# A change to a kernel

A Trainium2 kernel in raw Bass. Each change is traced through the code before it is run; then its result is given, and at the end why.

## The inputs

From the reference program:

~~~python
D_MODEL = 1024
BATCH = 1
SEQ = 256
DEPTH = 2
CTX_LEN = 256
GRID_W = 64
N_EVEN = (DEPTH + 1) // 2
N_ODD = DEPTH // 2
N_MOD = 9
D_FF = 2816
EPS = 1e-6
DA_HEADS = 4
DA_HD = 64
DA_VD = 2 * DA_HD
ML_HEADS = 4
ML_QK = 64
ML_V = 128
ML_CONV = 3
GLA_HEADS = 4
GLA_K = 128
GLA_V = 256
GLA_RANK = 16
GLA_TAU = 16.0
CHUNK = 64
Q_BLOCK = 128
ROPE_BASE = 10000.0
ROPE_AXIS = DA_HD // 2
EVEN_SPLITS = (DA_HEADS * 2 * DA_HD, DA_HEADS * 2 * DA_HD, DA_HEADS * DA_VD,
               2 * ML_HEADS * ML_QK, ML_HEADS * ML_V, ML_HEADS * ML_V, 4 * ML_HEADS)
EVEN_IN = sum(EVEN_SPLITS)
ODD_SPLITS = (GLA_HEADS * GLA_K, GLA_HEADS * GLA_K, GLA_HEADS * GLA_V, GLA_HEADS * GLA_V, 2 * GLA_RANK)
ODD_IN = sum(ODD_SPLITS)
_first_inputs = first_inputs
_narrow_inputs = first_inputs
N_MIXERS = 3
ROPE_THETA = 10000.0
LN_EPS = 1e-5
RMS_EPS = 1e-6
D_FF_2 = 4 * D_MODEL
MLA_HEADS = 8
MLA_Q_RANK = 512
MLA_KV_RANK = 256
MLA_NOPE = 128
MLA_ROPE = 64
MLA_V = 128
NA_HEADS = 16
def setup_inputs(seed=0):
    out = dict(first_inputs(seed))
    for name, value in second_inputs(seed + 1).items():
        if name != "x":
            out[name + "_2"] = value
    return out
def setup_inputs(seed=0):
    import zlib
    import numpy as np
    out = dict(_drawn_inputs(seed))
    spreads = {}
    factors = {'mlstm_conv_b': 3.464,
     'mlstm_norm_g': 3.177,
     'mla_q_norm_2': 8.0,
     'mla_kv_norm_2': 8.0,
     'na_b_qkv_2': 8.0,
     'na_rpb_2': 8.0}
    for name, (base, spread) in spreads.items():
        noise = np.random.default_rng([zlib.crc32(name.encode()), seed]).standard_normal(out[name].shape)
        drawn = base * np.exp(spread * noise) if base else spread * noise
        out[name] = jnp.asarray(drawn.astype(out[name].dtype))
    for name, factor in factors.items():
        out[name] = (out[name] * factor).astype(out[name].dtype)
    return out
~~~

## The kernel

This version passes the check below. Parts that the changes do not touch are left out, as marked.

~~~python
import math
from contextlib import ExitStack
import numpy as np
import concourse.bass as bass
from concourse import mybir
from concourse.alu_op_type import AluOpType as ALU
F32 = mybir.dt.float32
F32R = mybir.dt.float32r
BF16 = mybir.dt.bfloat16
ACT = mybir.ActivationFunctionType
AX = mybir.AxisListType
P = 128
D = 1024
DT = D // P
NC_TOK = 256
NX_TOK = 256
T = NC_TOK + NX_TOK
TT = T // P
GRID_W = 64
# ... lines 20 to 25 left out
SLOTS, LAG = 7, 2
ADA_SLOTS = 6
HD = 64
# ... lines 29 to 34 left out
GLA_CHUNK = 64
def constant_table():
    parts, at, n = [], {}, 0
# ... lines 38 to 42 left out
        at[name] = (n, n + a.shape[1])
# ... lines 44 to 70 left out
def columns(v):
    return np.asarray(v).reshape(-1, P).T
# ... lines 73 to 76 left out
    at, n = {}, 0
    for name, w in SMALL:
        at[name] = (n, n + w)
# ... lines 80 to 96 left out
    return np.ascontiguousarray(np.concatenate([parts[n] for n, _ in SMALL], 1))
# ... lines 98 to 110 left out
    n_up, out, at, done = len(up) // len(down), [], 0, 0
# ... lines 112 to 126 left out
def weight_stream(a):
# ... lines 128 to 146 left out
    uq = f("mla_w_uq_2")[0].reshape(512, 8, 192)
    nope, out["mla_pe"] = slabs(uq[..., :P].reshape(512, -1), 4), slabs(uq[..., P:].reshape(512, -1), 4)
    out["mla_uq0"], out["mla_uq2"] = nope[:2], nope[2:]
    ukv = f("mla_w_ukv_2")[0].reshape(256, 8, 2, P).transpose(0, 2, 1, 3).reshape(256, -1)
    out["mla_uk0"], out["mla_uk1"], out["mla_v0"], out["mla_v1"] = slabs(ukv, 2).reshape(4, 1, P, SLAB)
    out["mla_out"] = half_slabs(f("mla_w_o_2")[0], (0, 1))
    qkv = f("na_w_qkv_2")[0]
    q, v = slabs(qkv[:, :D], 8), slabs(qkv[:, 2 * D:], 2)
    out["na_k"], out["na_q"], out["na_q5"] = slabs(qkv[:, D:2 * D], 8), q[:5], q[5:]
    out["na_v0"], out["na_v1"] = v[:4], v[4:]
# ... lines 157 to 169 stand in the diff
    out["gla_gate"] = gate
    carry = np.ones(T, np.float32)
    carry[0] = 0.0
    carry[NC_TOK::GLA_CHUNK] = 0.0
    out["gla_carry"] = np.tile(carry, (P, 1))
    out["na_rpb"] = np.ascontiguousarray(np.asarray(a["na_rpb_2"])[0][:, ::-1, ::-1])
    out["na_bv"] = np.ascontiguousarray(np.broadcast_to(np.asarray(a["na_b_qkv_2"])[0, 2 * D:], (P, D)))
    out["tokens"] = np.ascontiguousarray(x)
    out["ctx_2"] = np.ascontiguousarray(feature_major(np.asarray(a["ctx_2"])[0]))
# ... lines 179 to 186 left out
CTX_PART, LAT_PART, BOTH = 0, 1, 2
COLS = (CTX, LAT, slice(0, T))
STREAMS_OF = ((0,), (1,), (0, 1))
FFN = {
# ... lines 191 to 197 left out
ADA_GROUP = 12
# ... lines 199 to 207 left out
PLAIN = {
# ... lines 209 to 213 left out
LAYER_NORMS = {"ln00": ("mla_out", 0, 0), "ln01": ("mlp0", 0, 1), "ln10": ("na_out", 1, 0), "ln11": ("mlp1", 1, 1)}
NORM_AFTER = {"ffn00": "n01", "even_out": "n02", "ffn01": "n10", "ffn10": "n11", "odd_out": "n12", "ffn11": "final",
# ... lines 216 to 221 left out
OUTS = {"even_out": BOTH, "odd_out": LAT_PART, "mla_out": BOTH, "na_out": LAT_PART}
# ... lines 223 to 269 left out
}
H_LAST_FIRST = {"mla_y": (4, SLAB0["mla_uq2"] + 1)}
def part_of(stage):
    return FFN[stage][3] if stage in FFN else OUTS[stage]
def bank_cols(p, s):
# ... lines 275 to 281 stand in the diff
    for turn in turns(n, names, more):
        yield from turn
def turns(n, names, more=lambda u: ()):
    rest = []
# ... lines 286 to 296 left out
        yield [r.pop(0) for r in rest if r]
# ... lines 298 to 300 left out
        for lane in lanes:
# ... lines 302 to 314 left out
        self.first, self.n, self.i = first, n, -1
# ... lines 316 to 330 left out
    bank, n = ring.next(), SIZES[f][c]
# ... lines 332 to 336 left out
def ffn_pieces(f, ring, head, tail):
    p, sizes, per = FFN[f][3], SIZES[f], n_up(f)
    first = [[piece for h in range(head // per) for piece in up_pieces(f, h, part, ring)] for part in (0, 1)]
    body = []
    for c, n in enumerate(sizes):
        for h in range(ups_at(f, c), ups_at(f, c + 1)):
            if h >= head // per:
                body += up_pieces(f, h, p, ring)
        last = c == len(sizes) - 1
        for k in range(DT - tail if last else DT):
# ... lines 347 to 359 stand in the diff
                yield "mods", first + (at - 1) // ADA_GROUP * ADA_GROUP, (at - 1) % ADA_GROUP + 1
        yield from piece[cut:]
def out_piece(name, k, half, p, ring):
    bank = ring.next()
# ... lines 364 to 367 left out
    squares = [(square_step(name), NORM_AFTER[name], k, s) for s in STREAMS_OF[p]] if final else []
    return [("out", name, k, half, p, bank), ("add", name, (name, k, half), k, p, bank), *done, *squares]
def out_pieces(name, ring, tail):
    body = [out_piece(name, k, 0, OUTS[name], ring) for k in range(DT - tail)]
    return body, [[out_piece(name, k, 0, part, ring) for k in range(DT - tail, DT)] for part in (0, 1)]
# ... lines 373 to 377 left out
    bank = ring.next()
# ... lines 379 to 381 left out
    first = [[fm_piece(name, j, part, ring) for j in range(head)] for part in (0, 1)]
    return first, [fm_piece(name, j, parts[j], ring) for j in range(head, len(places))]
# ... lines 384 to 395 left out
    first = SLAB0[name] + TM[name][3].index(g) * k_slabs
    for tt in range(TT):
        half, t = divmod(tt, 2)
        bank = ring.next()
        banks = (None, bank) if t else (bank, None)
        for at in range(0, k_slabs, n):
# ... lines 402 to 411 left out
    return [[("sum", tag, p), ("mean", tag, p)], *in_groups(tiles, (4, 5))]
# ... lines 413 to 421 left out
    for turn, first in units:
# ... lines 423 to 425 left out
        yield from (step for step in piece if step[0] in PRODUCTS)
# ... lines 427 to 431 left out
        yield [s for s in turn if s[0] != name], [s for s in turn if s[0] == name]
# ... lines 433 to 448 left out
    for j, at in enumerate((12, 13, 17)):
# ... lines 450 to 486 left out
    first = Ring(0, 4)
# ... lines 488 to 493 left out
    yield from beside([(step, []) for step in steps[:21]], pieces)
    yield from beside([(step, []) for step in steps[21:]], outs)
# ... lines 496 to 506 left out
        bank = ring.next()
# ... lines 508 to 510 left out
        bank = ring.next()
# ... lines 512 to 524 left out
def mla_steps(down, ring):
    square, add = (lambda tag, k: ("small_square", tag, k)), (lambda tag, k: ("small_sum", tag, k))
# ... lines 527 to 560 left out
        units[2 * t - 1][0].append(("na_bias", t))
    units[11][0].extend(("na_put", k) for k in range(4))
    yield from beside(units, pieces)
    yield from flat(pieces)
def order():
# ... lines 566 to 598 stand in the diff
    head, _ = fm_pieces("even_mqk", ring, 4)
    yield "ml_masks",
    yield from weave(head[0], ada_norm_groups("n01", 1))
    yield "gates", "even_out"
    yield from flat(head[1])
# ... lines 604 to 606 left out
    yield "cond", "ffn01", 0
    yield "scales", "n02"
    yield from flat(tail_c)
    yield from weave(tail_l, ada_norm_groups("n02", 0))
    head, body, (tail_c, tail_l) = ffn_pieces("ffn01", ring, 4, 4)
# ... lines 612 to 619 left out
    head, body, (tail_c, tail_l) = ffn_pieces("ffn10", ring, 4, 4)
# ... lines 621 to 629 left out
    head, _ = fm_pieces("odd_k", ring, 4)
# ... lines 631 to 641 left out
    _, body, _ = ffn_pieces("ffn11", ring, 0, 0)
# ... lines 643 to 645 left out
    head, body = fm_pieces("mla_down", ring, 5)
    yield from weave(head[0][:1], [[("sum", "final", 1), ("mean", "final", 1)], [("final_norm",)], plain_tiles("p00", 1)])
# ... lines 648 to 657 left out
    head, body, (tail_c, tail_l) = ffn_pieces("mlp0", ring, 5, 5)
# ... lines 659 to 666 left out
    head, body = fm_pieces("na_k", ring, 5)
# ... lines 668 to 681 left out
    _, body, _ = ffn_pieces("mlp1", ring, 0, 0)
# ... lines 683 to 685 left out
def schedule():
    for step in order():
        if step[0] == "done":
            if step[1] + SLOTS < N_SLABS:
                yield "fetch", step[1] + SLOTS
            if step[1] + SLOTS - LAG < N_SLABS:
                yield "split", step[1] + SLOTS - LAG
        else:
            yield step
class Signal:
# ... lines 696 to 706 stand in the diff
    "conv_act", "conv_dve", "conv_out", "out_gate", "maxed", "exped", "turn_copy", "recip", "first_scaled", "combined",
    "weigh_copy", "ml_masked", "ml_weighted", "ml_den", "even_mean", "even_root", "even_rstd",
    "even_scaled", "even_normed", "swish", "decay_act", "decay_dve", "decay_pool", "factor_act", "factor_dve",
    "factor_pool", "keys_copy", "inner_masked", "state_dve", "gla_copy", "gla_scaled", "gla_normed", "mla_scaled",
    "uq_out", "uk_out", "weights", "na_bias", "na_biased",
# ... lines 712 to 717 left out
class Lane:
    def __init__(self, m, engine):
        self.m, self.do, self.passed = m, engine, {}
    def wait_ge(self, name, key):
        if self.m.counting:
            return
        signal = self.m.signals[name]
        value = signal.at[key]
        if self.passed.get(name, 0) < value:
            self.passed[name] = value
            self.do.wait_ge(signal.sem, value)
    def mark(self, name, *keys, step=1):
        signal = self.m.signals[name]
        signal.value += step
        if self.m.counting:
            for key in keys:
                signal.at[key] = signal.value
        return signal.sem, step
class Model:
    def __init__(self, nc, stack, w, out):
        self.nc, self.stack, self.w, self.out = nc, stack, w, out
        self.signals = {n: Signal(stack.enter_context(nc.semaphore(n))) for n in SIGNALS}
        self.c_at = constant_table()[1]
        self.s_at, n_small = small_at()
        sb = self.sb
# ... lines 743 to 747 left out
        self.mods = sb("mods", (P, 240, 2))
        self.scales = sb("scales", (P, DT, 2))
        self.gates = sb("gates", (P, DT, 2))
        self.rstd = sb("rstd", (P, T))
        self.fcol = sb("fcol", (P, 2 * TT * 8))
        self.floor = sb("floor", (P, TT * 8))
        self.neg_lam = sb("neg_lam", (P, 4))
        self.cols = [sb(f"cols{i}", (P, 8)) for i in range(6)]
        with ExitStack() as own:
            self.low = [sb(f"split_low{i}", (P, SLAB), F32R, own=own) for i in range(SLOTS)]
        self.raw = [sb(f"raw{i}", (P, SLAB)) for i in range(SLOTS)]
        self.high = [sb(f"split_high{i}", (P, SLAB), F32R) for i in range(SLOTS)]
# ... lines 760 to 766 stand in the diff
            with ExitStack() as own:
                self.feed_forward_memory(f, own)
        with ExitStack() as own:
            self.big["even"] = self.sb("even_big", (P, 35, T), own=own)
            self.masks = self.sb("ml_masks", (P, 2 * 3 * P), own=own)
        with ExitStack() as own:
            self.big["odd"] = self.sb("odd_big", (P, 33, T), own=own)
            self.gla_kt = [self.sb(f"gla_kt{i}", (P, T), own=own) for i in range(2)]
            self.gate_w = self.sb("gla_gate", (48, 512), own=own)
            self.carry = self.sb("gla_carry", (P, T), own=own)
# ... lines 777 to 792 left out
    def sb(self, name, shape, dtype=F32, own=None):
        return (own or self.stack).enter_context(self.nc.sbuf_tensor(f"sb_{name}", list(shape), dtype))
# ... lines 795 to 816 left out
def ada_stage(n):
    return "ffn00" if n < 84 else "ffn01" if n < 144 else "ffn10" if n < 204 else "mlp0"
REGION = {"ffn01": ("h_low", ("even_y", 7)), "ffn10": ("x_new", ("ffn01", 7)), "mlp0": ("h_low", ("mla_y", 7)),
          "even": ("x_new", ("ffn00", 7)), "odd": ("x_new", ("ffn10", 7)), "na": ("x_new", ("mlp0", 7))}
def wait_for_x(lane, src, k, p):
    if src == "inputs":
        lane.wait_ge("inputs", "all")
    elif src == "final" and p == LAT_PART:
        lane.wait_ge("x_final", k)
    elif src == "final":
        lane.wait_ge("ctx2", "all")
    elif src in LAYER_NORMS:
        lane.wait_ge("ln_out", (src, k, p))
    else:
        lane.wait_ge("x_new", (src, k, p))
def wait_for_h_free(lane, tag, p, k):
    n, last = H_LAST_FIRST.get(tag, (0, None))
    if k < n:
        lane.wait_ge("gemm", last)
        return
    for part in STREAMS_OF[p]:
        if tag in H_LAST:
            lane.wait_ge("gemm", H_LAST[tag][part])
def sync_program(m, sp):
    do, w = sp.do, m.w
    def inputs():
        do.dma_start(m.small[:, :], w["small"]).then_inc(*sp.mark("inputs", step=16))
        do.dma_start(m.const[:, :], w["constants"]).then_inc(*sp.mark("inputs", step=16))
        do.dma_start(m.x[:, :, :], w["tokens"]).then_inc(*sp.mark("inputs", "all", step=16))
    def fetch(s):
        if s >= SLOTS:
            sp.wait_ge("gemm", s - SLOTS)
        do.dma_start(m.raw[s % SLOTS][:, :], w["weights"][s, :, :]).then_inc(*sp.mark(f"raw{s % SLOTS}", s, step=16))
    def cond(f, block):
# ... lines 851 to 856 stand in the diff
    def ml_masks():
        sp.wait_ge(*REGION["even"])
        do.dma_start(m.masks[:, :], w["ml_masks"]).then_inc(*sp.mark("ml_masks", "all", step=16))
    def gla_gate():
        sp.wait_ge(*REGION["odd"])
        do.dma_start(m.carry[:, :], w["gla_carry"]).then_inc(*sp.mark("gla_gate", step=16))
        do.dma_start(m.gate_w[:, :], w["gla_gate"]).then_inc(*sp.mark("gla_gate", "all", step=16))
    def ctx2():
        sp.wait_ge("scaled", ("n11", DT - 1, CTX_PART))
        do.dma_start(m.x[:, :, CTX], w["ctx_2"]).then_inc(*sp.mark("ctx2", "all", step=16))
    def na_bv():
        sp.wait_ge(*REGION["na"])
        do.dma_start(m.bv[:, :], w["na_bv"]).then_inc(*sp.mark("na_bv", "all", step=16))
    def na_rpb(pair):
        rpb, n_r, n_c = w["na_rpb"], 15, 31
        sp.wait_ge(*REGION["na"])
        for c in range(2):
            hd, raw = 2 * pair + c, m.na_raw[c]
            if pair:
                sp.wait_ge("na_bias", hd - 2)
            for r2 in range(2):
                at = bass.AP(rpb.tensor, hd * n_r * n_c + (4 + r2) * n_c + 15 - (GRID_W - 1), [[1, GRID_W], [n_c, NA_REL], [1, GRID_W]])
                do.dma_start(raw[r2 * GRID_W:(r2 + 1) * GRID_W, :].rearrange("p (m n) -> p m n", n=GRID_W), at).then_inc(
                    *sp.mark(f"rpb{c}", (hd, r2), step=16))
    def store():
        for k in range(DT):
            wait_for_x(sp, "ln11", k, LAT_PART)
# ... lines 884 to 900 stand in the diff
def pool_program(m, pool):
    do = pool.do
    def ada(n):
        if n % 2 == 0 and n >= 24:
            load_ada(m, pool, n)
    def add_up(kind, tag, k, p, new, other):
# ... lines 907 to 909 left out
        if k > 1:
            pool.wait_ge("added", (kind, tag, k - 1, p))
        do.tensor_tensor(acc, other if k == 1 else acc, new, ALU.add).then_inc(*pool.mark("added", (kind, tag, k, p)))
    def square(tag, k, p):
        pool.wait_ge("squared", (tag, k, p))
# ... lines 915 to 918 left out
    def centre(tag, p):
        for k in range(DT):
            square(tag, k, p)
    def rope(which, j, bank):
# ... lines 923 to 927 left out
        do.tensor_tensor(x, x, tmp, ALU.add).then_inc(*pool.mark("roped", (which, j)))
# ... lines 929 to 945 left out
    def gla_decay3(hd):
        la, cum, incl, excl = gla_tiles(m, 1)
        pool.wait_ge("decay_dve", ("rest", hd, 1))
        do.tensor_tensor(excl, excl, la, ALU.add).then_inc(*pool.mark("decay_pool", hd))
# ... lines 950 to 960 left out
    work = {"ada": ada, "square": square, "add_mean": add_mean, "centre": centre,
# ... lines 962 to 970 left out
def wait_for_fm(lane, name):
    lane.wait_ge("fm_act", name)
    if len(FM[name][0]) > 1:
        lane.wait_ge("fm_dve", name)
def wait_for_tile(lane, name, j):
    lane.wait_ge(fm_signal(name, j), (name, j))
# ... lines 977 to 983 left out
def scalar_program(m, act):
    do, identity = act.do, ACT.Identity
    squares_busy = [None, None]
    def split(s):
        act.wait_ge(f"raw{s % SLOTS}", s)
        do.activation(m.high[s % SLOTS][:, :], m.raw[s % SLOTS][:, :], identity).then_inc(*act.mark("split_high", s))
# ... lines 990 to 995 stand in the diff
        elif k >= 2:
            act.wait_ge("added", ("square", tag, max(k - 2, 1), p))
        do.activation(m.squares[k % 2][:, COLS[p]], m.x[:, k, COLS[p]], ACT.Square).then_inc(*act.mark("squared", (tag, k, p)))
    def square(tag, k, p):
        wait_for_x(act, NORMS[tag][0], k, p)
        squared(tag, k, p)
    def centre(tag, p):
        for k in range(DT):
            act.wait_ge("centred", (tag, k, p))
            squared(tag, k, p)
    def square_of(i, src, n, key, busy):
        if squares_busy[i]:
            act.wait_ge(*squares_busy[i])
        do.activation(m.squares[i][:, 0:n], src, ACT.Square).then_inc(*act.mark("squared", key))
        squares_busy[i] = busy
    def small_square(tag, k):
        src = sums_tile(m, tag, k)
        wait_for_tile(act, "mla_down", k + (3 if tag == "mla_q" else 1))
        square_of(k % 2, src, src.shape[-1], (tag, k), ("summed", (tag, k)))
    def mean(tag, p):
        rstd = m.rstd[:, COLS[p]]
        act.wait_ge("mean", (tag, p))
        do.activation(rstd, rstd, ACT.Sqrt).then_inc(*act.mark("root", (tag, p)))
    def scaled(tag, k, p):
        first, shift = NORMS[tag][2:4]
        wait_for_h_free(act, tag, p, k)
        act.wait_ge("scaled", (tag, k, p))
        do.activation(m.hh[:, k, COLS[p]], m.temp[k % 5][:, COLS[p]], identity,
                      bias=m.mods[:, first + shift * DT + k, p:p + 1]).then_inc(*act.mark("h_high", (tag, k, p)))
    def plain(tag, k, p):
        src, _, first, shift, scale = PLAIN[tag]
        wait_for_x(act, src, k, p)
        act.wait_ge("scales", tag)
        if k >= 5:
            act.wait_ge("h_low", (tag, k - 5, p))
        do.activation(m.temp[k % 5][:, COLS[p]], m.x[:, k, COLS[p]], identity, scale=m.scales[:, k, p:p + 1],
                      bias=m.mods[:, first + shift * DT + k, p:p + 1]).then_inc(*act.mark("plain", (tag, k, p)))
    def put_high(tag, k, p, src):
        wait_for_h_free(act, tag, p, k)
        do.activation(m.hh[:, k, COLS[p]], src, identity).then_inc(*act.mark("h_high", (tag, k, p)))
# ... lines 1036 to 1038 left out
    def layer_norm(tag, p):
        _, layer, which = LAYER_NORMS[tag]
# ... lines 1041 to 1045 left out
    def first_of(f, h, p, bank, func, name):
        src = m.bank[bank][:, :] if p == BOTH else m.bank[bank][:, 0:NC_TOK]
        act.wait_ge("gemm", ("up", f, h, 0, p))
        if h >= 2:
            act.wait_ge("hidden_low", (f, h - 2, p) if p < BOTH else (f, h - 2))
        do.activation(m.temp[h % 2][:, COLS[p]], src, func).then_inc(*act.mark(name, (f, h, p)))
# ... lines 1052 to 1055 left out
    def hidden(f, h, p):
        i, before = h % n_hidden(f), h - n_hidden(f)
        act.wait_ge("hidden_raw" if FFN[f][0] == "swiglu" else "relu_squared", (f, h, p))
        if before >= 0:
            act.wait_ge("gemm", ("down", f, chunk_of(f, before)))
        do.activation(m.hidden[f][i][:, m.hidden_cols(f, p)], m.temp[h % 2][:, COLS[p]], identity).then_inc(
            *act.mark("hidden_high", (f, h, p)))
    def fm(name, j, p, bank):
# ... lines 1064 to 1069 left out
        src = m.bank[bank][:, :] if p == BOTH else m.bank[bank][:, 0:NC_TOK]
# ... lines 1071 to 1074 left out
        stage, (first, _, k_slabs, _) = stage_of(name), TM[name]
# ... lines 1076 to 1104 left out
        do.activation(y, x, identity, scale=m.S("conv_w", 4 + j, 1), bias=m.S("conv_b", j, 1)).then_inc(*act.mark("conv_act", j))
# ... lines 1106 to 1132 left out
        at = EVEN_WT[hd % 2]
# ... lines 1134 to 1145 left out
        stage, tile, bank = {"da": ("even", EVEN_Q + hd, 6), "ml": ("even", EVEN_ML_Y[hd % 4], 6),
                             "mla": ("mla", MLA_QN + hd, 6)}[kind]
# ... lines 1148 to 1238 left out
        first, at = (MLA_QC, 0) if tag == "mla_q" else (MLA_KC, 4)
# ... lines 1240 to 1265 left out
    def mla_turn(u):
        pair, qt = divmod(u, TT)
        if u == 0:
            act.wait_ge("h_low", ("mla_c", 3))
            act.wait_ge("h_low", ("mla_c", 5))
# ... lines 1271 to 1277 stand in the diff
            "da_turn": lambda u: even_turn("da", u), "ml_turn": lambda u: even_turn("ml", u), "weigh": weigh,
            "add_squares": add_squares, "ml_weights": ml_weights, "even_stat": even_stat,
            "even_norm": even_norm, "swish": swish, "gla_decay0": gla_decay0, "gla_decay1": gla_decay1,
            "gla_factors": gla_factors, "gla_keys": gla_keys, "gla_out": gla_out, "gla_square": gla_square, "gla_norm": gla_norm,
            "mla_norm": mla_norm, "uq_copy": uq_copy, "mla_scores": mla_scores, "mla_turn": mla_turn,
            "na_scores": na_scores, "na_turn": na_turn, "na_put": na_put}
    for name, *args in schedule():
        if name in work:
            work[name](*args)
# ... lines 1287 to 1307 left out
def vector_program(m, dve):
    do = dve.do
    last_low = [None]
    def split(s):
        i = s % SLOTS
        dve.wait_ge("split_high", s)
# ... lines 1314 to 1337 stand in the diff
        else:
            first, shift, scale = PLAIN[tag][2:]
        sc = m.mods[:, first + scale * DT:first + (scale + 1) * DT, :]
        dve.wait_ge("mods", mods_key(first + scale * DT, DT))
        if tag in BEFORE_SCALES:
            dve.wait_ge("plain", (BEFORE_SCALES[tag], DT - 1, LAT_PART))
        if tag in PLAIN:
            do.tensor_scalar(m.scales[:, :, :], sc, 1.0, None, ALU.add).then_inc(*dve.mark("scales", tag))
        else:
            gb = m.S("norm_g", gain, DT).rearrange("p (t o) -> p t o", o=1).broadcast_to([P, DT, 2])
            do.scalar_tensor_tensor(m.scales[:, :, :], sc, 1.0, gb, ALU.add, ALU.mult).then_inc(*dve.mark("scales", tag))
    def gates(f):
        first, gate, factor = GATES[f]
        src = m.mods[:, first + gate * DT:first + (gate + 1) * DT, :]
        dve.wait_ge("mods", mods_key(first + gate * DT, DT))
        do.tensor_scalar(m.gates[:, :, :], src, factor, None, ALU.mult).then_inc(*dve.mark("gates", f))
    def mean(tag, p):
        tiles, dim, eps = SUMS[tag]
        rstd = m.rstd[:, COLS[p]]
        if tag in NORMS or tag in LAYER_NORMS:
            src = m.bank[6 + p][:, 0:NC_TOK]
            dve.wait_ge("summed", (tag, p))
        else:
            src = m.bank[sums_bank(tag)][:, 0:T if p == BOTH else NX_TOK]
            dve.wait_ge("summed", (tag, tiles - 1))
        do.tensor_scalar(rstd, src, 1.0 / dim, eps, ALU.mult, ALU.add).then_inc(*dve.mark("mean", (tag, p)))
        dve.wait_ge("root", (tag, p))
        do.reciprocal(rstd, rstd).then_inc(*dve.mark("rstd", (tag, p)))
    def scaled(tag, k, p):
        dve.wait_ge("rstd", (tag, p))
        dve.wait_ge("scales", tag)
# ... lines 1369 to 1373 left out
    def put_low(tag, k, p):
        first, shift = NORMS[tag][2:4]
        dve.wait_ge("h_high", (tag, k, p))
        do.scalar_tensor_tensor(m.hl[:, k, COLS[p]], m.temp[k % 5][:, COLS[p]], m.mods[:, first + shift * DT + k, p:p + 1],
                                m.hh[:, k, COLS[p]].bitcast(F32), ALU.add, ALU.subtract).then_inc(
            *dve.mark("h_low", (tag, k, p), (tag, k)))
        last_low[0] = tag, k, p
    def low_of(tag, k, p, src):
        dve.wait_ge("h_high", (tag, k, p))
        do.tensor_tensor(m.hl[:, k, COLS[p]], src, m.hh[:, k, COLS[p]].bitcast(F32), ALU.subtract).then_inc(
# ... lines 1384 to 1387 left out
    def centre(tag, p):
        dve.wait_ge("summed", ("mean", tag, p))
        for k in range(DT):
            x = m.x[:, k, COLS[p]]
            do.scalar_tensor_tensor(x, m.bank[6 + p][:, 0:NC_TOK], -1.0 / D, x, ALU.mult, ALU.add).then_inc(
                *dve.mark("centred", (tag, k, p)))
    def layer_norm(tag, p):
        _, layer, which = LAYER_NORMS[tag]
        dve.wait_ge("rstd", (tag, p))
# ... lines 1397 to 1400 left out
    def mult(f, h, p, bank):
        temp = m.temp[h % 2][:, COLS[p]]
        src = m.bank[bank][:, :] if p == BOTH else m.bank[bank][:, 0:NC_TOK]
        dve.wait_ge("silu", (f, h, p))
        dve.wait_ge("gemm", ("up", f, h, 1, p))
        do.tensor_tensor(temp, temp, src, ALU.mult).then_inc(*dve.mark("hidden_raw", (f, h, p)))
    def relu(f, h, p, bank):
        temp = m.temp[h % 2][:, COLS[p]]
        src = m.bank[bank][:, :] if p == BOTH else m.bank[bank][:, 0:NC_TOK]
        dve.wait_ge("relu", (f, h, p))
        do.tensor_tensor(temp, temp, src, ALU.mult).then_inc(*dve.mark("relu_squared", (f, h, p)))
# ... lines 1412 to 1416 left out
    def add(stage, piece, k, p, bank):
# ... lines 1418 to 1425 left out
    def fm(name, j, p, bank):
        if fm_signal(name, j) == "fm_act":
            return
        stage, src = stage_of(name), m.bank[bank][:, :] if p == BOTH else m.bank[bank][:, 0:NC_TOK]
# ... lines 1430 to 1441 left out
        stage, (first, _, k_slabs, _) = stage_of(name), TM[name]
# ... lines 1443 to 1457 left out
    def forget(n):
# ... lines 1459 to 1476 left out
        if n == 1:
            dve.wait_ge("gate_dve", "g")
            do.tensor_tensor_scan(rows(2), one.broadcast_to([8, T]), rows(0), NEG, ALU.mult, ALU.max).then_inc(*dve.mark("gate_dve", "left"))
            for c in (CTX, LAT):
                last = None if c.start == 0 else c.start - 1
# ... lines 1482 to 1588 left out
        gain, bank = (m.neg_lam[:, 1:2], j % 3) if kind == "da" else (m.S("ml_norm_g", j, 1), 6)
# ... lines 1590 to 1659 left out
        first, at, gain = (MLA_QC, 0, "q_norm") if tag == "mla_q" else (MLA_KC, 4, "kv_norm")
# ... lines 1661 to 1675 left out
    def na_bias(pair):
        mask = m.C("na_mask").rearrange("p (o n) -> p o n", o=1).broadcast_to([P, NA_REL, GRID_W])
        for c in range(2):
            hd = 2 * pair + c
            raw, bias = [t[:, :].rearrange("p (m n) -> p m n", n=GRID_W) for t in (m.na_raw[c], m.na_bias[hd % 4])]
# ... lines 1681 to 1684 left out
    def na_scores(u):
        at = (2 - 2 * (u % 2)) * GRID_W
        for c in range(2):
# ... lines 1688 to 1690 left out
            do.tensor_tensor(bank[:, LAT], bank[:, LAT], m.na_bias[hd % 4][:, at:at + NX_TOK], ALU.add).then_inc(
# ... lines 1692 to 1712 left out
    def final_norm():
        dve.wait_ge("rstd", ("final", LAT_PART))
        for k in range(DT):
            x = m.x[:, k, LAT]
            do.scalar_tensor_tensor(x, x, m.S("final_g", k, 1), m.rstd[:, LAT], ALU.mult, ALU.mult).then_inc(
                *dve.mark("x_final", k))
    work = {"split": split, "ada": ada, "mods": mods, "scales": scales, "gates": gates, "mean": mean, "scaled": scaled,
# ... lines 1720 to 1736 left out
def tensor_program(m, pe):
    do = pe.do
    read = {}
    def free(bank):
        if bank in read:
            pe.wait_ge(*read[bank])
    def products(out, terms, start=True, stop=True):
        for j, (wait, ah, al, bh, bl) in enumerate(terms):
# ... lines 1745 to 1748 left out
            last = do.matmul(out, al, bh, start=False, stop=stop and j == len(terms) - 1)
        return last
# ... lines 1751 to 1753 left out
    def h_product(bank, tag, s, p):
        free(bank)
        pe.wait_ge("split_low", s)
        return products(m.bank[bank][:, 0:T if p == BOTH else NC_TOK], [
            (("h_low", (tag, k, p) if p in H_PARTS.get(tag, (0, 1)) else (tag, k)), *columns_of(s % SLOTS, k), *m.h_term(k, p)) for k in range(DT)])
    def add_up(tag, p, key):
# ... lines 1760 to 1765 stand in the diff
        do.matmul(m.bank[6 + p][:, 0:NC_TOK], m.C("ones"), m.squares[k % 2][:, COLS[p]], start=k == 0, stop=k == DT - 1).then_inc(
            *pe.mark("summed", ("first", k, p), (tag, p)))
        read[6 + p] = "mean", (tag, p)
    def sum_of_squares(tag, p):
        pe.wait_ge("added", ("square", tag, DT - 1, p))
        add_up(tag, p, (tag, p))
        read[6 + p] = "mean", (tag, p)
    def mean_sum(tag, p):
        pe.wait_ge("added", ("x", tag, DT - 1, p))
        add_up(tag, p, ("mean", tag, p))
        read[6 + p] = "centred", (tag, DT - 1, p)
    def small_sum(tag, k):
        tiles, bank = SUMS[tag][0], sums_bank(tag)
# ... lines 1779 to 1781 left out
        pe.wait_ge("squared", (tag, k))
        do.matmul(m.bank[bank][:, 0:n], m.C("ones"), m.squares[k % 2][:, 0:n], start=k == 0, stop=k == tiles - 1).then_inc(
            *pe.mark("summed", (tag, k)))
        read[bank] = "mean", (tag, p)
    def up(f, h, ab, p, bank):
        s = up_slab(f, h, ab)
        h_product(bank, H_OF[f], s, p).then_inc(*pe.mark("gemm", ("up", f, h, ab, p), s))
        read[bank] = ("relu_squared" if n_up(f) == 1 else "hidden_raw" if ab else "silu"), (f, h, p)
    def down(f, c, k, p, bank):
        n, cols = SIZES[f][c], m.hidden_cols(f, p)
        free(bank)
        for t in range(n):
# ... lines 1794 to 1796 left out
            pe.wait_ge("split_low", s)
            pe.wait_ge("hidden_low", (f, h))
            last = products(m.bank[bank][:, 0:T if p == BOTH else NC_TOK], [
# ... lines 1800 to 1804 left out
            if keys:
                last.then_inc(*pe.mark("gemm", *keys))
        read[bank] = "x_new", ("x", f, c, k, p)
    def fm(name, j, p, bank):
        s = fm_slab(name, j)
        h_product(bank, H_OF[name], s, p).then_inc(*pe.mark("gemm", ("fm", name, j, p), s))
        read[bank] = fm_signal(name, j), (name, j, p)
    def out(name, k, half, p, bank):
        halves, tag = OUT_HALVES.get(name), H_OF[name]
        keys = [("x", name, k, half, p), *(("out", name, k, half, part) for part in STREAMS_OF[p])]
        if halves:
            s, first = SLAB0[name] + 4 * half + k // 2, halves[half]
            free(bank)
            pe.wait_ge("split_low", s)
            terms = [(("h_low", (tag, first + i)), *columns_of(s % SLOTS, k % 2 * 4 + i), *m.h_term(first + i, OUT_H.get(name, p))) for i in range(4)]
            last = products(m.bank[bank][:, 0:T if p == BOTH else NC_TOK], terms)
            keys += [s] if k % 2 else []
        else:
            s = SLAB0[name] + k
            last = h_product(bank, tag, s, p)
            keys.append(s)
        last.then_inc(*pe.mark("gemm", *keys))
        read[bank] = "x_new", ("x", name, k, half, p)
    def tm(name, g, half, i, s, banks):
        stage, (_, first, k_slabs, _) = stage_of(name), TM[name]
        pe.wait_ge("split_low", s)
        for t in range(2):
# ... lines 1832 to 1842 left out
            last = products(m.bank[bank][:, :], terms, start=i == 0, stop=i == k_slabs - 1)
# ... lines 1844 to 1852 left out
    def forget(n):
# ... lines 1854 to 1857 left out
        for i, r in enumerate((1, 3)):
            for tt in range(TT):
                last = do.transpose(m.bank[7][:, (TT * i + tt) * 8:(TT * i + tt + 1) * 8], m.rows(r)[:, tt * P:(tt + 1) * P],
                                    m.C("ident")[0:8, 0:8])
        last.then_inc(*pe.mark("gates_turned", "all"))
        read[7] = "fcol", "copy"
# ... lines 1864 to 1873 left out
        read[bank] = "rope_sin", (which, j)
# ... lines 1875 to 1883 left out
    def turn(kind, u, bank, temp, n):
        nk = n // P
        free(bank)
        for kt in range(nk):
            last = do.transpose(m.bank[bank][:, kt * P:(kt + 1) * P], temp[:, kt * P:(kt + 1) * P], m.C("ident"))
        last.then_inc(*pe.mark("turned", (kind, u)))
        read[bank] = "turn_copy", (kind, u)
# ... lines 1891 to 1896 left out
    def pair_turn(kind, u, n):
        for c in range(2):
# ... lines 1899 to 1901 left out
            for kt in range(n // P):
                last = do.transpose(m.bank[bank][:, kt * P:(kt + 1) * P], m.temp[2 * (u % 3) + c][:, kt * P:(kt + 1) * P], m.C("ident"))
# ... lines 1904 to 1909 left out
    def na_weigh(pair):
# ... lines 1911 to 1915 left out
        for kt in range(TT):
            for c in range(2):
                hd = 2 * pair + c
                last = do.matmul(m.bank[6][HD * c:HD * c + HD, 0:NX_TOK], vals[:, kt, hd * HD:(hd + 1) * HD],
                                 m.big["na"][:, NA_WT[c] + kt, LAT], start=kt == 0, stop=kt == TT - 1)
        last.then_inc(*pe.mark("weighed", ("na", 2 * pair), ("na", 2 * pair + 1)))
        read[6] = "weigh_copy", ("na", 2 * pair + 1)
    def weigh(kind, hd):
# ... lines 1924 to 1929 left out
        stage, first, col, wt, bank = {
            "da": ("even", EVEN_V, 0, EVEN_WT, 6), "ml": ("even", EVEN_V, 512, EVEN_WT, 6),
            "mla": ("mla", MLA_V, 0, MLA_WT, 6)}[kind]
        free(bank)
        vals, at = m.vals(stage, first), wt[hd % 2]
        for kt in range(TT):
            c = slice(0 if kt < NC_TOK // P else NC_TOK, T)
            last = do.matmul(m.bank[bank][:, c], vals[:, kt, col + hd * P:col + (hd + 1) * P], m.big[stage][:, at + kt, c],
                             start=kt == 0, stop=kt == TT - 1)
        last.then_inc(*pe.mark("weighed", (kind, hd)))
        read[bank] = "weigh_copy", (kind, hd)
# ... lines 1941 to 1946 left out
        read[7] = "even_mean", kind
# ... lines 1948 to 1963 left out
        read[2] = "ml_weighted", u
    def spread(kind, j):
        bank = j % 3 if kind == "da" else 6
# ... lines 1967 to 1970 left out
        read[bank] = "even_scaled", (kind, j)
# ... lines 1972 to 1979 left out
    def gla_keys(hd):
        for d in range(2):
            pe.wait_ge("factor_pool", (hd, d))
            free(2 * d)
            for tt in range(TT):
                kd = gla_kd(m, hd, d, tt // 2)
                last = do.transpose(m.bank[2 * d][:, tt * P:(tt + 1) * P], kd[:, tt % 2 * P:(tt % 2 + 1) * P], m.C("ident"))
# ... lines 1987 to 1990 left out
    def gla_scores(hd):
        for d in range(2):
# ... lines 1993 to 1995 left out
            for tile in range(2):
                c = slice(tile * P, (tile + 1) * P)
                last = do.matmul(m.bank[bank][:, c], gla_qk(m, hd, d, 1)[:, c], gla_qk(m, hd, d, 0)[:, c], start=True, stop=True)
            last.then_inc(*pe.mark("inner_scored", (hd, d)))
            read[bank] = "inner_masked", (hd, d, 1)
    def gla_state(hd):
        wait_for_tm("odd_tm", hd // 2)
        for d in range(2):
            pe.wait_ge("keys_copy", (hd, d))
            free(2 * d)
            for tt in range(2):
                last = do.matmul(m.bank[2 * d][:, 0:256], m.gla_kt[d][:, tt * P:(tt + 1) * P], v(hd, tt, 0, 256), start=tt == 0, stop=tt == 1)
# ... lines 2008 to 2010 left out
        return do.matmul(out, a, b, start=start, stop=True, skip_group_check=True)
    def gla_inner(hd):
        o = m.bank[6 + hd % 2]
        free(6 + hd % 2)
        for d in range(2):
            a_t = m.temp[4 + d][:, 256:512]
            for tile in range(2):
                pe.wait_ge("inner_masked", (hd, d, tile))
                for et in range(2):
                    last = add_to_out(o[:, et * 256 + tile * P:et * 256 + (tile + 1) * P], v(hd, 2 + tile, et * P, P),
                                      a_t[:, tile * P:(tile + 1) * P], start=d == tile == et == 0)
            last.then_inc(*pe.mark("inner_out", (hd, d)))
    def gla_chunk(hd, n):
        at = [n, N_CHUNKS - 1 - n]
# ... lines 2025 to 2033 left out
        for d, c in enumerate(at):
            state = m.temp[4 + d]
            pe.wait_ge("state_dve", (hd, d, n - 1))
            for et in range(2):
                last = add_to_out(o[:, et * 256 + c * GLA_CHUNK:et * 256 + (c + 1) * GLA_CHUNK], state[:, et * P:(et + 1) * P],
                                  gla_qk(m, hd, d, 0)[:, c * GLA_CHUNK:(c + 1) * GLA_CHUNK])
            last.then_inc(*pe.mark("chunk_out", (hd, d, n)))
# ... lines 2041 to 2044 left out
    def uq(i, t, bank):
        s = uq_slab(i)
        pe.wait_ge("split_low", s)
# ... lines 2048 to 2050 left out
        read[bank] = "uq_out", 2 * i + t
    def uk(i, t, bank):
        s = SLAB0[f"mla_uk{i}"]
        pe.wait_ge("split_low", s)
# ... lines 2055 to 2057 left out
        read[bank] = "uk_out", 4 * i + t
    def mla_scores(u):
# ... lines 2060 to 2069 left out
        for c in range(2):
# ... lines 2071 to 2073 left out
            read[bank] = "exped", ("mla", u, c)
    def na_scores(u):
        tile, qt = divmod(u, 2)
        wait_for_tile(pe, "na_q", tile)
        wait_for_fm(pe, "na_k")
        for c in range(2):
            free((2 * u + c) % 3)
        for c in range(2):
            bank, rows = (2 * u + c) % 3, slice(HD * c, HD * c + HD)
# ... lines 2083 to 2089 stand in the diff
            "gla_scores": gla_scores, "gla_state": gla_state, "gla_inner": gla_inner, "gla_sum": gla_sum, "gla_chunk": gla_chunk,
            "uq": uq, "uk": uk, "mla_scores": mla_scores, "na_scores": na_scores}
    for name, *args in schedule():
        if name in work:
            work[name](*args)
def build_program(nc, w, out):
    with ExitStack() as stack:
        m = Model(nc, stack, w, out)
# ... lines 2098 to 2120 left out
~~~

## The check

Each version is built for the chip and then run in the instruction-level simulator with its race detector on. The run must end, and the outputs must be finite and agree with the reference within bounds. A version can fail by a data race, a semaphore race, a deadlock, NaN or inf, wrong values, a read of memory that it has not written, or a refusal by the build. The simulator fills memory that was never written with NaN and refuses most reads of bytes that still belong to an earlier tile. The race detector takes semaphore waits and drains, with what follows from them, as order. Queue order serves between TensorE's matmuls and transposes, except in the row-tile case below; on another engine it does not order a compute instruction's write after an earlier compute instruction's read, whatever the distance. It also counts as data races, when nothing orders them, two engines on one PSUM bank and 32-partition quadrant, reads included; two matmuls from different row tiles of one tiling mode into one bank and quadrant; and two Pool instructions in which different Q7 cores both read or both write the same 16 partitions, the cores being counted from each operand's start partition. A wait on an engine's compute instruction covers its earlier compute instructions. Most reads of SBUF or PSUM bytes last written under another tensor's name are refused, padding included.

## Change 1, to the kernel above

~~~diff
--- before.py
+++ after.py
@@ -157,13 +157,15 @@
     out["na_out"] = half_slabs(f("na_w_o_2")[0], (0, 1))
     return np.concatenate([*[out[name] for name, _ in STREAM], np.zeros((1, P, SLAB), np.float32)])
 def modulation_stream(a):
-    w = [np.asarray(a[n])[l].T.reshape(-1, P, D) for n in ("ada_w", "ada_w_2") for l in range(2)]
-    return np.concatenate(w)
+    w = np.concatenate([np.asarray(a[n])[l].T.reshape(-1, P, D) for n in ("ada_w", "ada_w_2") for l in range(2)])
+    first = w[:DT].reshape(DT, P, DT, P).transpose(0, 3, 2, 1).reshape(DT, P, D)
+    return np.concatenate([first, w[DT:]])
 def feature_major(x):
     return np.asarray(x).reshape(-1, DT, P).transpose(2, 1, 0)
 def lay_out(a):
     x = np.concatenate([feature_major(np.asarray(a["ctx"])[0]), feature_major(np.asarray(a["x"])[0])], 2)
     out = {"weights": weight_stream(a), "ada": modulation_stream(a)}
+    out["cond_col"] = np.ascontiguousarray(np.stack([columns(np.asarray(a[n]).reshape(D)) for n in ("c_ctx", "c")], 2).reshape(P, 2 * DT))
     out["cond"] = np.stack([np.broadcast_to(np.asarray(a[n]).reshape(D), (P, D)) for n in ("c_ctx", "c", "c_ctx_2", "c_2")], 1)
     gate = np.zeros((48, 512), np.float32)
     gate[0:16], gate[32:48] = np.asarray(a["gla_w_gate"])[0]
@@ -275,7 +277,8 @@
     return COLS[s] if p == BOTH else slice(0, NC_TOK)
 def n_keys(qt):
     return NC_TOK if qt < NC_TOK // P else T
-MOD_GROUPS = [0, 16] + [first + g for _, first, n, _ in FFN.values() for g in range(0, n, ADA_GROUP)]
+ADA_FIRST = [n for k in range(DT) for n in (DT + k, k)]
+MOD_GROUPS = [0, 8, 16] + [first + g for _, first, n, _ in FFN.values() for g in range(0, n, ADA_GROUP)]
 def mods_key(first, n):
     return max(g for g in MOD_GROUPS if g <= first + n - 1)
 def skewed(n, names, more=lambda u: ()):
@@ -347,13 +350,18 @@
             body.append(down_piece(f, c, k, p, ring, square_step(f) if last else None))
     end = [[down_piece(f, len(sizes) - 1, k, part, ring, square_step(f)) for k in range(DT - tail, DT)] for part in (0, 1)]
     return first, body, end
-def with_ada(f, body):
+def with_ada(f, body, lead=()):
     _, first, n, _ = FFN[f]
-    over, at = len(body) - 6, 0
+    over, at = len(body) - 6 - len(lead), 0
     for i, piece in enumerate(body):
         cut = next((j for j, step in enumerate(piece) if step[0] in ("hidden_low", "done")), len(piece))
         yield from piece[:cut]
-        while at < n and at * over < (i + 1) * n:
+        if i < len(lead):
+            yield "ada", lead[i]
+            if i == len(lead) - 1:
+                yield "mods", lead[0], len(lead)
+                yield "gates", f
+        while at < n and at * over < (i + 1 - len(lead)) * n:
             yield "ada", first + at
             at += 1
             if at % ADA_GROUP == 0 or at == n:
@@ -566,33 +574,30 @@
     ring = Ring(0, 6)
     head, body, (tail_c, tail_l) = ffn_pieces("ffn00", ring, 4, 4)
     yield "cond", "ffn00", 0
+    yield "cond_col",
     yield "cond_silu", "ffn00"
-    for n in range(ADA_SLOTS):
-        yield "ada", n
-    yield "inputs",
-    for n in range(ADA_SLOTS, 16):
-        yield "ada", n
-        if n >= 16 - SLOTS:
-            yield "fetch", n - 16 + SLOTS
-        if n == 12:
-            for p in (0, 1):
-                for k in range(DT):
-                    yield "first_square", "n00", k, p
-                yield "mean", "n00", p
+    squares = [("first_square", "n00", k, p) for p in (0, 1) for k in range(DT)]
+    for i, n in enumerate(ADA_FIRST):
+        yield ("ada_block" if n < DT else "ada"), n
+        if i == 7:
+            yield "inputs",
+        if i >= 8:
+            yield from squares[2 * (i - 8):2 * (i - 7)]
+        if i >= 16 - SLOTS:
+            yield "fetch", i - 16 + SLOTS
+        if i in (13, 15):
+            yield "mean", "n00", (i - 13) // 2
+    yield "mods", 8, 8
+    yield "scales", "n00"
     yield "split", 0
-    yield "mods", 0, 16
-    yield "scales", "n00"
+    yield "mods", 0, 8
     first, *tiles = ada_norm_groups("n00", 0)
     yield from weave([[("split", s)] for s in range(1, SLOTS - LAG)], tiles)
     first, *tiles = ada_norm_groups("n00", 1)
     yield from weave(head[0], tiles)
-    for n in range(16, 24):
-        yield "ada", n
-    yield "mods", 16, 8
-    yield "gates", "ffn00"
     yield "lambda",
     yield from flat(head[1])
-    yield from with_ada("ffn00", body)
+    yield from with_ada("ffn00", body, range(16, 24))
     yield "scales", "n01"
     yield from flat(tail_c)
     yield from weave(tail_l, ada_norm_groups("n01", 0))
@@ -696,11 +701,11 @@
     def __init__(self, sem):
         self.sem, self.value, self.at = sem, 0, {}
 SIGNALS = (
-    "inputs", *(f"raw{i}" for i in range(SLOTS)), "cond", *(f"{n}{i}" for n in ("ada", "ada_first") for i in range(ADA_SLOTS)), "ml_masks",
+    "inputs", *(f"raw{i}" for i in range(SLOTS)), "cond", "cond_col", *(f"{n}{i}" for n in ("ada", "ada_first") for i in range(ADA_SLOTS)), "ml_masks",
     "gla_gate", "ctx2", "na_bv", "rpb0", "rpb1", "stored",
     "gemm", "summed", "swapped", "gates_turned", "scored", "turned", "weighed", "squares_added", "g_spread",
     "spread", "decay_in", "keys_turned", "inner_scored", "state_in", "inner_out", "chunk_in", "chunk_out",
-    "split_high", "split_low", "cond_silu", "ada_dot", "mods", "scales", "gates", "squared", "added", "mean", "root", "rstd",
+    "split_high", "split_low", "cond_silu", "ada_dot", "ada_block", "mods", "scales", "gates", "squared", "added", "mean", "root", "rstd",
     "scaled", "h_high", "h_low", "silu", "relu", "relu_squared", "hidden_raw", "hidden_high", "hidden_low", "x_new",
     "x_final", "x_scaled", "plain", "centred", "ln_scaled", "ln_out", "fm_act", "fm_dve", "tm_act", "tm_dve",
     "gate_act", "gate_dve", "fcol", "floor_act", "lambda_dve", "lambda_act", "rope_sin", "rope_cos", "roped",
@@ -760,7 +765,8 @@
         self.temp = [sb(f"temp{i}", (P, T)) for i in range(6)]
         self.acc = self.temp[5]
         self.squares = [sb(f"square{i}", (P, T)) for i in range(2)]
-        self.ada_col = sb("ada_col", (P, 16, 2))
+        self.ada_col = sb("ada_col", (P, 12, 2))
+        self.cond_col = sb("cond_col", (P, 2 * DT))
         self.bank = [stack.enter_context(nc.psum_tensor(f"bank{i}", [P, 512], F32)) for i in range(8)]
         self.ada, self.cond, self.hidden, self.hidden_low, self.big = {}, {}, {}, {}, {}
         for f in FFN:
@@ -851,6 +857,8 @@
         if f in REGION:
             sp.wait_ge(*REGION[f])
         do.dma_start(m.cond[f][:, :, :], w["cond"][:, 2 * block:2 * block + 2, :]).then_inc(*sp.mark("cond", f, step=16))
+    def cond_col():
+        do.dma_start(m.cond_col[:, :], w["cond_col"]).then_inc(*sp.mark("cond_col", "all", step=16))
     def ada(n):
         if n % 2 or n < 24:
             load_ada(m, sp, n)
@@ -884,17 +892,21 @@
         do.dma_start(m.out, m.x[:, :, LAT]).then_inc(*sp.mark("stored", "all", step=16))
         sp.wait_ge("stored", "all")
         do.nop()
-    work = {"inputs": inputs, "fetch": fetch, "cond": cond, "ada": ada, "ml_masks": ml_masks, "gla_gate": gla_gate,
+    work = {"inputs": inputs, "fetch": fetch, "cond": cond, "cond_col": cond_col, "ada": ada, "ada_block": ada, "ml_masks": ml_masks, "gla_gate": gla_gate,
             "ctx2": ctx2, "na_bv": na_bv, "na_rpb": na_rpb, "store": store}
     for name, *args in schedule():
         if name in work:
             work[name](*args)
+def ada_slot(n):
+    return (ADA_FIRST.index(n) if n in ADA_FIRST else n) % ADA_SLOTS
 def ada_signal(n):
-    return f"ada_first{n % ADA_SLOTS}" if n < 24 else f"ada{n % ADA_SLOTS}"
+    return f"ada_first{ada_slot(n)}" if n < 24 else f"ada{ada_slot(n)}"
 def load_ada(m, lane, n):
-    f, i = ada_stage(n), n % ADA_SLOTS
-    if n >= ADA_SLOTS:
-        lane.wait_ge("ada_dot", n - ADA_SLOTS)
+    f, i = ada_stage(n), ada_slot(n)
+    at = ADA_FIRST.index(n) if n in ADA_FIRST else n
+    if at >= ADA_SLOTS:
+        before = (ADA_FIRST[at - ADA_SLOTS] if at - ADA_SLOTS < len(ADA_FIRST) else at - ADA_SLOTS)
+        lane.wait_ge("ada_block" if before < DT else "ada_dot", before)
     if f in REGION:
         lane.wait_ge(*REGION[f])
     lane.do.dma_start(m.ada[f][i][:, :], m.w["ada"][n, :, :]).then_inc(*lane.mark(ada_signal(n), n, step=16))
@@ -990,6 +1002,9 @@
     def cond_silu(f):
         act.wait_ge("cond", f)
         do.activation(m.cond[f][:, :, :], m.cond[f][:, :, :], ACT.Silu).then_inc(*act.mark("cond_silu", f))
+    def cond_col():
+        act.wait_ge("cond_col", "all")
+        do.activation(m.cond_col[:, :], m.cond_col[:, :], ACT.Silu).then_inc(*act.mark("cond_silu", "columns"))
     def squared(tag, k, p):
         if k >= 2 and tag == "n00":
             act.wait_ge("summed", ("first", k - 2, p))
@@ -1271,7 +1286,7 @@
         pair_turn("mla", u, pair, qt, n_keys(qt) // P, MLA_WT)
     def na_turn(u):
         pair_turn("na", u, u // 2, 2 + u % 2, TT, NA_WT)
-    work = {"split": split, "cond_silu": cond_silu, "square": square, "first_square": square, "centre": centre, "small_square": small_square, "mean": mean,
+    work = {"split": split, "cond_silu": cond_silu, "cond_col": cond_col, "square": square, "first_square": square, "centre": centre, "small_square": small_square, "mean": mean,
             "scaled": scaled, "plain": plain, "plain_put": plain_put, "layer_norm": layer_norm, "silu": silu, "relu": relu,
             "hidden": hidden, "fm_copy": fm, "tm_copy": tm,
             "forget": forget, "lambda": lam, "conv": conv, "out_gate": out_gate, "da_scores": da_scores,
@@ -1314,24 +1329,29 @@
         do.tensor_tensor(m.low[i][:, :], m.raw[i][:, :], m.high[i][:, :].bitcast(F32), ALU.subtract).then_inc(
             *dve.mark("split_low", s))
     def ada(n):
-        f, i, first = ada_stage(n), n % ADA_SLOTS, max(g for g in MOD_GROUPS if g <= n)
+        f, i, first = ada_stage(n), ada_slot(n), max(g for g in MOD_GROUPS if g <= n)
         dve.wait_ge(ada_signal(n), n)
         dve.wait_ge("cond_silu", f)
-        if n == first and n:
+        if n == first and n > DT:
             dve.wait_ge("mods", max(g for g in MOD_GROUPS if g < n))
         if last_low[0]:
             dve.wait_ge("h_low", last_low[0])
         for s in range(2):
-            if n:
+            if n > DT:
                 dve.wait_ge("ada_dot", (n - 1, s))
             do.tensor_tensor_reduce(out=m.junk(s), in0=m.ada[f][i][:, :], in1=m.cond[f][:, s, :], scale=1.0, scalar=0.0,
                                     op0=ALU.mult, op1=ALU.add, accum_out=m.ada_col[:, n - first, s:s + 1]).then_inc(
                 *dve.mark("ada_dot", (n, s), *([n] if s else [])))
     def mods(first, n):
-        dve.wait_ge("ada_dot", first + n - 1)
         dve.wait_ge("inputs", "all")
         b = m.S("ada_b", first, n).rearrange("p (t o) -> p t o", o=1).broadcast_to([P, n, 2])
-        do.tensor_tensor(m.mods[:, first:first + n, :], m.ada_col[:, 0:n, :], b, ALU.add).then_inc(*dve.mark("mods", first))
+        if first == 0:
+            dve.wait_ge("ada_block", n - 1)
+            src = m.bank[5][:, 0:2 * n].rearrange("p (t o) -> p t o", o=2)
+        else:
+            dve.wait_ge("ada_dot", first + n - 1)
+            src = m.ada_col[:, 0:n, :]
+        do.tensor_tensor(m.mods[:, first:first + n, :], src, b, ALU.add).then_inc(*dve.mark("mods", first))
     def scales(tag):
         if tag in NORMS:
             first, shift, scale, gain = NORMS[tag][2:]
@@ -1760,6 +1780,15 @@
         bank = 6 + p
         free(bank)
         do.matmul(m.bank[bank][:, 0:NC_TOK], m.C("ones"), m.acc[:, COLS[p]], start=True, stop=True).then_inc(*pe.mark("summed", key))
+    def ada_block(n):
+        tile = m.ada["ffn00"][ada_slot(n)]
+        pe.wait_ge(ada_signal(n), n)
+        pe.wait_ge("cond_silu", "columns")
+        for k in range(DT):
+            last = do.matmul(m.bank[5][:, 2 * n:2 * n + 2], tile[:, k * P:(k + 1) * P], m.cond_col[:, 2 * k:2 * k + 2],
+                             start=k == 0, stop=k == DT - 1)
+        last.then_inc(*pe.mark("ada_block", n))
+        read[5] = "mods", 0
     def first_square(tag, k, p):
         pe.wait_ge("inputs", "all")
         pe.wait_ge("squared", (tag, k, p))
@@ -2083,7 +2112,7 @@
             do.matmul(m.bank[bank][:, :], m.na_q[rows, tile, qt * P:(qt + 1) * P], m.big["na"][rows, NA_K + tile, :],
                       start=True, stop=True).then_inc(*pe.mark("scored", ("na", u, c)))
             read[bank] = "exped", ("na", u, c)
-    work = {"sum": sum_of_squares, "first_square": first_square, "mean_sum": mean_sum, "small_sum": small_sum, "up": up, "down": down, "fm": fm,
+    work = {"sum": sum_of_squares, "first_square": first_square, "ada_block": ada_block, "mean_sum": mean_sum, "small_sum": small_sum, "up": up, "down": down, "fm": fm,
             "out": out, "tm": tm, "forget": forget, "rope": rope, "da_scores": da_scores, "da_turn": da_turn,
             "ml_turn": ml_turn, "mla_turn": mla_turn, "na_turn": na_turn, "weigh": weigh, "sum_squares": sum_squares,
             "ml_weights": ml_weights, "spread": spread, "gla_decay0": gla_decay0, "gla_keys": gla_keys,
~~~

### Trace

1. Hunks, in order.
- `modulation_stream`: the first eight ada blocks are stored transposed. `lay_out` gains `cond_col` (P, 16).
- `ADA_FIRST` = 8,0,9,1,...,15,7. `MOD_GROUPS` gains 8.
- `with_ada` gains `lead`.
- `order()`: new start. Ada 16..23 move into the ffn00 body, followed there by mods 16 and gates.
- `SIGNALS`: `cond_col` and `ada_block` added.
- SBUF: `ada_col` shrinks from 16 to 12 rows, and `cond_col` is added (64 B per partition).
- SP: `cond_col` DMA. `ada_slot` and `load_ada` are remapped.
- ACT: Silu on `cond_col`.
- DVE: `ada` conditions change, and `mods` for group 0 reads PSUM bank 5.
- PE: `ada_block` writes bank 5, columns 2n..2n+1.

2. Layout. Is the transposed product right? `w[:DT].reshape(DT, P, DT, P)` is [n, m, k, p]. Transpose (0,3,2,1) gives [n, p, k, m], so tile[p, k*128+m] = W[n*128+m, k*128+p]. `columns` gives [p, k], and stacking on axis 2 and flattening gives column 2k+s. The matmul with lhsT tile[:, k*P:(k+1)*P] (128x128) and rhs `cond_col[:, 2k:2k+2]` sums over p, and k runs 0..7. The output is [128, 2] at column 2n+s. The DVE view `p (t o) -> p t o` with o=2 gives t=n, o=s, matching `mods[:, n, s]`. Block count: 144+96=240, unchanged.

3. PSUM bits. Each n starts with `start=k == 0`, which clears the bits of the whole bank 5. The Trainium skill's PSUM page says only bits are cleared, not data, and groups n run one after another, so no open partial sum is hit. The eight finished results stay readable. 8 x 2 = 16 columns are written, and `0:2 * n` with n=8 reads exactly 16.

4. Bank 5 ownership. First use has no earlier tenant among the printed steps: first_square uses 6 and 7. `read[5] = "mods", 0` makes the ring's first use of bank 5 wait through `free`. DVE mods(0) waits `ada_block` key 7, the last PE increment. Only one operand of that add is in PSUM. PE writing and DVE reading the bank are thus ordered both ways.

5. Slots. Index i of ADA_FIRST uses slot i%6. Even indices are DVE blocks, odd ones PE blocks. Index 6 (n=11) waits for index 0 (n=8) through `ada_dot`. Index 7 (n=3) waits for `ada_block` 0. n=16 (slot 4) looks at index 10, which is 13: `ada_dot` 13. n=17 (slot 5) looks at index 11, which is 5: `ada_block` 5. n=22 has at-6=16, not below 16, so `ada_dot` 16. n=24 (slot 0, Pool queue) waits `ada_dot` 18. Each refill waits for the true last reader.

6. Semaphores on slots. `ada_first5` reaches 16, 32, 48, 64 for indices 5, 11, n=17, n=23. Each DMA is issued after the previous reader, which had waited for the full count. No two in-flight DMAs share a count.

7. `cond_silu`. ACT meets `cond_col` first, so "columns" is 1 and "ffn00" is 2. PE waits 1, DVE waits 2, one engine increments in order. The two DMAs have separate semaphores.

8. DVE `ada`. n=8: first=8, no `mods` wait because `n > DT` is false; nothing earlier used `ada_col`. n=9 waits (8, s). n=15 lands in row 7. n=16: first=16, waits mods 8, whose add read `ada_col`; rows 0..7. n=24 waits mods 16. Later groups have at most 12 rows, so 12 suffices.
`junk` is in lines left out; its back-to-back writes keep the (n-1, s) waits, and mods(8) still waits `ada_dot` 15 before the norm work.

9. Does anyone read the shift before mods 0? `scales` waits `mods_key(8, 8)` = 8, value 1, which no longer covers 0..7. ACT `scaled` reads `m.mods[:, first + shift * DT + k]` and waits only for DVE's `scaled`. On the DVE queue mods(0) precedes every n00 `scaled`, and a wait on an engine's compute instruction covers its earlier compute instructions. `put_low` on DVE waits `h_high`, which follows that ACT instruction. Ordered.
Values of `mods`: group 8 is 1, group 0 is 2, group 16 is 3; each key is read by its own stored value, so the non-ascending order does no harm.

10. Start schedule. squares holds 16 steps; i=8..15 take two each. p=0 is finished at i=11, its mean comes at i=13; p=1 finishes at i=15, and the mean with (15-13)//2=1 follows. Fetches: i=9 gives 0, i=15 gives 6, seven in all. `inputs` is yielded at i=7, before the squares and before mods. PE first_square groups in banks 6 and 7 interleave with bank 5 groups, in separate banks.
Deadlock? The SP load at index 7 waits for PE block 0, which needs only its DMA and `cond_col`, both issued earlier. DVE mean at 13 waits for ACT root; ACT waits for PE sums scheduled earlier; PE waits for loads up to index 13, which wait for readers up to index 7. No wait points forward.

11. `with_ada` lead. Pieces 0..7 emit ada 16..23, and within piece 7, before its `hidden_low`, come mods 16 and gates. Could a down piece's `add` need the gates before that? ffn00 has 22 hidden tiles, with tiles 0 and 1 in the head. If the first chunk has at least six tiles, at least 4 x 2 = 8 up pieces precede the first down, so gates come in time. SIZES and `ups_at` are left out; this cannot be fixed from print, though a 1024-column slab of eight tiles would make such a size natural. This is the open spot.
With 60 body pieces, over=60-6-8=46. At i=7 the test is 0 < 0, false, so ada 24 starts at i=8, after mods 16. At i=53 the bound is 46*60, so all 60 blocks are emitted.

12. `gates("ffn00")` waits `mods_key(16, 8)` = 16, value 3. `lambda` now runs before ada 16..23; its body is left out and nothing printed ties it to those blocks. `scales n01` comes after the body as before.

13. Operands and space. The fp32 matmul has 128 rows, 128 columns and N=2; it starts at partition 0, all legal. `ada_col` loses 32 B and `cond_col` adds 64 B, a growth of 32 B. `cond_col` is written by DMA, then Silu, then read, each behind a wait. Two more semaphores is a small growth.

14. Weighing. No printed line yields a race, a missing key or a forward wait. The riskiest new access is ACT's read of the shift in `mods[:, 0:8]`, closed by the DVE `scaled` wait after mods(0) in queue order. The remaining doubt is the gates against the first down piece, in unseen chunk sizes. The forecast is a pass.

Verdict before the run: it passes the check (chance of passing: 82 in 100).

### Result

The version passed the check. It also gave the right result on a Trainium2 chip.

## Why change 1 passed

A near version deadlocked:

~~~text
DeadlockException: Deadlock detected!
simulate(): machine quiescent with 27 timeline(s) still parked — deadlock:
  core 0 I-155: parked on SemWait { wait: SyncWait { sync_type: semaphore, id: 154, ant_name: Some("squared"), wait_mode: sem_ge_imm, wait_value: Some(15), wait_reg: None }, receive_overhead_ns: 29 }
  core 0 I-16769: parked on SemWait { wait: SyncWait { sync_type: semaphore, id: 156, ant_name: Some("mean"), wait_mode: sem_ge_imm, wait_value: Some(2), wait_reg: None }, receive_overhead_ns: 8 }
[cut]
~~~

From that version to this one:

~~~diff
--- before.py
+++ after.py
@@ -586,6 +586,6 @@
         if i >= 16 - SLOTS:
             yield "fetch", i - 16 + SLOTS
-        if i in (12, 14):
-            yield "mean", "n00", (i - 12) // 2
+        if i in (13, 15):
+            yield "mean", "n00", (i - 13) // 2
     yield "mods", 8, 8
     yield "scales", "n00"
~~~

The weak point is where `yield "mean", "n00", ...` sits among the first squares. `yield from squares[2 * (i - 8):2 * (i - 7)]` gives part 0 at i=8..11 and part 1 at i=12..15, with k=6 and 7 of part 1 at i=15. `if i in (13, 15):` puts the mean of part 1 after them, because the squares are yielded earlier in the same trip.

The near version had `if i in (12, 14):`, so the mean of part 1 came at i=14, before k=6 and 7. ACT's `mean` waits for DVE's "mean" of part 1. DVE waits for "summed" `(tag, p)`, whose key is stored at k=7. PE first needs the squares of k=6 and 7, which stand behind ACT's blocked `mean`.

The message fits. "squared" at 15 is part 1, k=6 (8 + 7), which is PE's wait in `first_square`. "mean" at 2 is the wait in ACT's `mean`. It names no engines, so I-155 on PE and I-16769 on ACT are likely. DVE's wait is not in the printed part.

The rule comes from the code: each engine's program follows `schedule()`, so a step that waits must not precede, on an engine in its own cycle, the step that feeds it.

The trace in hindsight. The forecast was right. Step 10 decided it: "p=1 finishes at i=15, and the mean with (15-13)//2=1 follows". Its deadlock walk covered the mean at 13 and did not walk the one at 15, where the near version broke; the count just before closes that case.

Step 9's "waits only for DVE's `scaled`" skips the call `wait_for_h_free(act, tag, p, k)`, whose `H_LAST` is not printed. Step 11's six-tile first chunk and 60 body pieces rest on left-out `SIZES` and `ups_at`, and step 8 leaves `junk` unseen. The passing simulator run and the right chip result settle the open doubt that gates might come after the first down piece.

To carry over. When a change interleaves a reduction's steps with other work in one shared schedule, count the trip that yields the last input of each part, and check that the step in which an engine waits for the result comes after it on that same engine.
